# A change to a kernel

A Trainium2 kernel in raw Bass. Each change is traced through the code before it is run; then its result is given, and at the end why.

## The inputs

From the reference program:

~~~python
D_MODEL = 1024
BATCH = 1
SEQ = 256
DEPTH = 1
CTX_LEN = 256
GRID_W = 64
POOL_WINDOWS = (2, 4, 8, 16)
POOL_GROUPS = len(POOL_WINDOWS)
POOL_GROUP_DIM = 128
POOL_WIDTH = POOL_GROUPS * POOL_GROUP_DIM
GLA_HEADS = 4
GLA_DK = D_MODEL // 2
GLA_DV = D_MODEL
GLA_HK = GLA_DK // GLA_HEADS
GLA_HV = GLA_DV // GLA_HEADS
GLA_GATE_RANK = 16
GLA_GATE_NORMALIZER = 16.0
GLA_CHUNK = 64
N_BRANCHES = 2
IN_WIDTHS = (POOL_WIDTH, GLA_DK, GLA_DK, GLA_DV, GLA_DV, N_BRANCHES * D_MODEL, 2 * GLA_GATE_RANK)
IN_SPLITS = tuple(int(s) for s in np.cumsum(IN_WIDTHS)[:-1])
D_IN = int(sum(IN_WIDTHS))
N_GROUPS = 4
EXPERTS_PER_GROUP = 8
N_EXPERTS = N_GROUPS * EXPERTS_PER_GROUP
TOP_K_IN_GROUP = 2
D_EXPERT = D_MODEL // 2
MOD_CHUNKS = 6
EPS = 1e-6
DEPTH_2 = 2
HEAD_DIM = 64
N_MIXERS = 2
MOBA_HEADS = 16
MOBA_BLOCK = 256
MOBA_TOPK = 3
MOBA_Q_CHUNK = 32
DIL_GROUPS = ((128, 1), (512, 4), (2048, 16))
DIL_HEADS_PER_GROUP = 4
DIL_HEADS = DIL_HEADS_PER_GROUP * len(DIL_GROUPS)
def setup_inputs(seed=0):
    out = dict(first_inputs(seed))
    for name, value in second_inputs(seed + 1).items():
        if name != "x":
            out[name + "_2"] = value
    return out
def setup_inputs(seed=0):
    import zlib
    import numpy as np
    out = dict(_drawn_inputs(seed))
    spreads = {}
    factors = {'c_ctx': 3.33,
     'norm1_g': 3.456,
     'gla_a2_f': 3.613,
     'gla_a2_b': 3.747,
     'gla_onorm_g': 6.762,
     'pool_scale': 3.187,
     'router_grp_b': 64.0,
     'router_exp_b': 64.0,
     'norm2_g': 8.0}
    for name, (base, spread) in spreads.items():
        noise = np.random.default_rng([zlib.crc32(name.encode()), seed]).standard_normal(out[name].shape)
        drawn = base * np.exp(spread * noise) if base else spread * noise
        out[name] = jnp.asarray(drawn.astype(out[name].dtype))
    for name, factor in factors.items():
        out[name] = (out[name] * factor).astype(out[name].dtype)
    return out
~~~

## The kernel

This version passes the check below. Parts that the changes do not touch are left out, as marked.

~~~python
import numpy as np
import concourse.bass as bass
from concourse import mybir
from contextlib import ExitStack
P = 128
D = 1024
KT = D // P
T = 256
TT = T // P
CH = 64
NCH = T // CH
NH = 4
HV = 256
# ... lines 14 to 17 left out
NE, NG, EG = 32, 4, 8
DE = 512
FF = 4096
SLAB = 4096
HD = 64
# ... lines 23 to 26 left out
GATE_NORM = 16.0
NEG = -1e30
SLOTS = 32
CAP = SLOTS
SC_W = 384
def constants():
# ... lines 33 to 35 left out
    parts = {
# ... lines 37 to 43 left out
    for g, w in enumerate(WINDOWS):
        lo = np.clip(t % CH - w // 2, 0, CH)
        hi = np.clip(t % CH + w // 2, 0, CH)
        inside = chunk & (s % CH >= lo) & (s % CH < hi)
        parts[f"pool{g}"] = inside / (hi - lo) - (s == t)
    freq = (1.0 / (10000.0 ** (np.arange(0, HD, 2, dtype=np.float32) / HD))).astype(np.float32)
# ... lines 50 to 56 stand in the diff
    parts["desc8"] = np.broadcast_to(np.arange(8, 0, -1.0), (P, 8))
    at, cols, n = {}, [], 0
    for name, a in parts.items():
        a = np.asarray(a, np.float32)
        at[name] = (n, a.shape[1])
# ... lines 62 to 87 left out
EXPERTS_PER_TURN = 4
TURNS = NE // EXPERTS_PER_TURN
# ... lines 90 to 98 left out
def slab_plan():
    order = [("mod", s) for s in MODS]
# ... lines 101 to 105 left out
    for l in range(2):
        for i in range(len(PRODUCTS[l])):
            key = product_half(l, i)[:2]
# ... lines 109 to 112 left out
def bank_plan():
    order = [("vectors", 0, "V")]
# ... lines 115 to 135 left out
    order += [("u", 0, "A"), ("u", 1, "A"), ("g", 0, "A")]
    order += [("pool", i, "V") for i in range(2)] + [("g", 1, "A")] + [("y1", i, "V") for i in range(2)]
    order += [("g", i, "A") for i in range(2, 4)] + [("oT", i, "V") for i in range(4)]
# ... lines 139 to 147 stand in the diff
        order += [("xT", (2 * l + 1, i), "V") for i in range(4)]
        order += [(f"ff{l}", i, "A") for i in range(FF // 256)]
        if l == 0:
# ... lines 151 to 155 left out
RING, MOE_RING = 4, 6
# ... lines 157 to 164 left out
HALVES = [("w_in", s, u) for s in range(5, 11) for u in range(2)]
# ... lines 166 to 174 left out
HALF_AT = {key: n for n, key in enumerate(HALVES)}
# ... lines 176 to 190 left out
def build(nc, a, out):
# ... lines 192 to 196 left out
    AX = mybir.AxisListType
    ctx = ExitStack()
    with ctx:
        def sem(name):
            return ctx.enter_context(nc.semaphore(name))
        def sb(name, shape):
            return ctx.enter_context(nc.sbuf_tensor(name, shape, F32))
        NC = sum(w for _, w in CONST_AT.values())
        const = sb("const", [P, NC])
        def C(name):
            o, w = CONST_AT[name]
            return const[:, o:o + w]
        ident, ones = C("ident"), C("ones")
        K1 = 1024
        ARENA = 45 * K1 + 9 * SC_W
        arena_at = -(-nc.sbuf_base // 32) * 32
        slots_mem = sb("slots", [P, 16 * K1])
        arena = sb("arena", [P, ARENA - 16 * K1])
        def at(o, *dims):
            n = int(np.prod(dims))
            assert o + n <= ARENA
            names = " ".join(f"x{i}" for i in range(len(dims)))
            v = slots_mem[:, o:o + n] if o + n <= 16 * K1 else arena[:, o - 16 * K1:o - 16 * K1 + n]
            if len(dims) == 1:
                return v
            return v.rearrange(f"p ({names}) -> p {names}", **{f"x{i}": d for i, d in enumerate(dims)})
        slot = [at(SLAB * i, SLAB) for i in range(RING)] + [at((32 + 4 * i) * K1, SLAB) for i in range(MOE_RING - RING)]
        xT = at(16 * K1, KT, T)
        hT = at(18 * K1, KT, T)
# ... lines 226 to 247 left out
        osq = at(27 * K1 + 512, HV)
        mod_row = at(44 * K1, 2, 512)
        ez = [at(o * K1, 4, DK) for o in (20, 34)]
# ... lines 251 to 256 stand in the diff
        o_ = 26 * K1
        pick = at(o_, TT, EXPERTS_PER_TURN * SLOTS)
# ... lines 259 to 297 left out
        squared = [at(45 * K1 + 512, D), at(42 * K1, D)]
# ... lines 299 to 307 left out
        zhi = split_at("zhi", 18 * K1, KT, T)
        zlo = split_at("zlo", 20 * K1, KT, T)
        w_pool = at(45 * K1, POOLG, P)
# ... lines 311 to 317 stand in the diff
        mod = sb("mod", [P, 2 * KT, 2])
        scale1 = sb("scale1", [P, 2, KT])
        lsum = sb("lsum", [P, TT, 2])
        nmean = sb("nmean", [P, TT])
        lss = sb("lss", [P, TT])
        lstd = sb("lstd", [P, TT])
# ... lines 324 to 327 left out
        decay = sb("decay", [P, 2, NH, NCH])
        factor = sb("factor", [P, 2, NH, 6])
# ... lines 330 to 343 stand in the diff
        nmax = sb("nmax", [P, TT, MOBA_H])
        ssum = sb("ssum", [P, TT, MOBA_H])
# ... lines 346 to 349 left out
        OPENED = 2
        ring = ctx.enter_context(nc.psum_tensor("ring", [P, RB, 512], F32))
        acc = ctx.enter_context(nc.psum_tensor("acc", [P, TT, D], F32))
# ... lines 353 to 355 left out
        router_in = sem("router_weights_in")
# ... lines 357 to 361 left out
        used = sem("slab_used")
        bank_full = sem("bank_full")
        freed = {"V": sem("bank_freed_by_vector"), "A": sem("bank_freed_by_scalar")}
# ... lines 365 to 369 left out
        summed = sem("accumulated_half_done")
# ... lines 371 to 376 left out
        d_full = sem("dense_bank_full")
        d_act = sem("dense_scalar_done")
# ... lines 379 to 385 stand in the diff
        def freed_by(g):
            return freed[OWNER[g]], sum(o == OWNER[g] for o in OWNER[:g + 1])
        def moved(eng, name, i):
            eng.wait_ge(*freed_by(BANK_AT[name, i]))
# ... lines 390 to 398 left out
        def turn_moved(eng, it, kind, j, back=0):
# ... lines 400 to 404 left out
        def finished(h):
            name, s, u = HALVES[h]
            if h in SUMMED:
                return summed, SUMMED.index(h) + 1
            if h < MIXER_HALVES:
                mixer_use = {"gla_br": ("ygla", 2 * s + u), "w_in": ("g", 2 * (s - 5) + u) if s < 7 else ("gate", 2 * (s - 7) + u)}
                return bank_full, BANK_AT[mixer_use[name]] + 1
            l, i = int(name[-1]), 2 * s + u
            if name[:-1] == "qkv":
                return G["projected"], l * len(PRODUCTS[0]) + h - HALF_AT[name, 0, 0] + 1
            name = f"ff{l}"
            return bank_full, BANK_AT[name, i] + 1
# ... lines 417 to 462 left out
        def slab_freed(n):
            name, s = SLABS[n]
            if name == "moe":
                e, j = divmod(s, 3)
                turn, e = divmod(e, EXPERTS_PER_TURN)
# ... lines 468 to 501 left out
        def _(sp):
# ... lines 503 to 520 left out
            for (name, s), n in SLAB_AT.items():
                if (name, s) == ("w_in", 2):
                    sp.dma_start(w_lr[:, :, :], a["w_in"][0][:, 5632:5664].rearrange("(k p) n -> p k n", p=P)).then_inc(lr_in, 16)
                    for j in range(4):
                        d = "fb"[j % 2]
                        sp.dma_start(a2[32 * j:32 * j + RANK, :], a["gla_a2_" + d][0]).then_inc(lr_in, 16)
                        sp.dma_start(a2[32 * j + RANK:32 * j + RANK + 1, :], a["gla_ab_" + d]).then_inc(lr_in, 16)
                if (name, s) == ("w_in", 3):
                    sp.dma_start(const[:, P + 2:], a["consts"][:, P + 2:]).then_inc(consts_in, 16)
                if (name, s) == ("mod", 4):
                    sp.wait_ge(G["h_ready"], KT)
                    for j, dst in enumerate((bc_g1, bc_sh2, bc_gain2, bc_g2)):
                        spread(dst, a["b_mod"][0][(2 + j) * D:(3 + j) * D], bc_in)
                if (name, s) == ("mod", 6):
                    sp.dma_start(w_pool[:, :, :], a["pool_w"][0].rearrange("g c e -> c g e")).then_inc(pool_in, 16)
# ... lines 536 to 543 stand in the diff
                if (name, s) == ("w_in", 8):
                    sp.wait_ge(bank_full, BANK_AT["y1", 1] + 1)
# ... lines 546 to 548 left out
                if n == SLAB_AT["qkv0", 0] + RING:
                    sp.wait_ge(G["flag_ready"], 1)
                    with sp.If(sp.value_load(flag[0:1, 0:1]) > 0):
                        with sp.Fori(0, NE) as e:
                            sp.wait_ge(d_used, e + 1)
# ... lines 554 to 584 left out
        def _(act):
            n_step = [0]
            def link(ins):
                n_step[0] += 1
                ins.then_inc(a_step, 1)
                act.wait_ge(a_step, n_step[0])
            def take(name, i):
                act.wait_ge(bank_full, BANK_AT[name, i] + 1)
                return bank_of(name, i)
# ... lines 594 to 663 left out
            def value_tokens(i):
                s, j = divmod(i, 4)
                dst = (vx, vc)[j // 2]
# ... lines 667 to 724 left out
            for i in range(4):
                split_hi(12 + i + WB)
                act.wait_ge(G["z_ready"], i + 1)
                v = slice(2 * i, 2 * i + 2)
                act.activation(zhi[:, v, :], sq[:, v, :], ACT.Copy).then_inc(G["zhi_ready"], 1)
            for h in range(16 + WB, MIXER_HALVES):
                split_hi(h)
            def token_std(n, tt, src, dst, eps, bias=0.0):
                act.activation(dst, src, ACT.Square, bias=bias, accum_out=lss[:, tt:tt + 1]).then_inc(G["ssq_ready"], 1)
                act.wait_ge(G["ssq_ready"], TT * n + tt + 1)
                act.activation(lstd[:, tt:tt + 1], lss[:, tt:tt + 1], ACT.Sqrt, bias=oeps[:, eps:eps + 1], scale=1.0 / D).then_inc(G["lstd_ready"], 1)
# ... lines 736 to 755 stand in the diff
                    act.activation(dst, b, func).then_inc(freed["A"], 1)
                out_of("x", 0, xs[:, 0:4, :, :], turn_bank("x", 0).rearrange("p (k j s) -> p k j s", k=4, j=EXPERTS_PER_TURN))
# ... lines 758 to 761 left out
            act.wait_ge(G["flag_ready"], 1)
# ... lines 763 to 784 left out
            for l in range(2):
# ... lines 786 to 796 left out
                def exps(g, j):
# ... lines 798 to 800 left out
                    act.activation(sc[:, j, P:SC_W], sc[:, j, P:SC_W], ACT.Exp, bias=nmax[:, 1, h:h + 1],
                                   accum_out=ssum[:, 1, h:h + 1]).then_inc(G["exp_ready"], 1)
# ... lines 803 to 895 left out
        def _(dve):
            n_step = [0]
            def link(ins):
                n_step[0] += 1
                ins.then_inc(v_step, 1)
                dve.wait_ge(v_step, n_step[0])
            def take(name, i):
                dve.wait_ge(bank_full, BANK_AT[name, i] + 1)
                return bank_of(name, i)
            def split_lo(h):
# ... lines 906 to 908 left out
                dve.wait_ge(G["whi_ready"], h + 1)
                if rotates(h):
                    dve.tensor_tensor(in_half(lo, 0), of_half(raw, 0), in_half(hi.bitcast(F32), 0), ALU.subtract)
                    dve.tensor_tensor(in_half(lo, 1), of_half(raw, 1), in_half(hi.bitcast(F32), 1), ALU.subtract).then_inc(G["split_ready"], 1)
                else:
# ... lines 914 to 919 stand in the diff
                o = COL[name][0] + k
                return cols[:, o:o + n]
            b = take("vectors", 0)
            dve.tensor_copy(cols[:, :], b[:, 0:NVEC]).then_inc(freed["V"], 1)
            moved(dve, "vectors", 0)
            def mod_cols(s):
# ... lines 926 to 928 left out
                ins.then_inc(freed["V"], 1)
            def mod_bc(s):
                b = take("mod_bc", s)
                dst = (bc_g1, bc_sh2, bc_gain2, bc_g2)[s // 2 - 2][:, 512 * (s % 2):512 * (s % 2) + 512]
                if s == 4:
                    dve.wait_ge(bc_in, 16 * 4)
                dve.tensor_tensor(dst, b, dst, ALU.add).then_inc(freed["V"], 1)
# ... lines 936 to 940 left out
                    dve.tensor_scalar(src[:, tt, :], src[:, tt, :], nstd[:, TT * n + tt:TT * n + tt + 1], None, ALU.mult).then_inc(G["tn_ready"], 1)
# ... lines 942 to 944 left out
                dve.tensor_copy(xT[:, 4 * q:4 * q + 4, tt * P:(tt + 1) * P], b).then_inc(freed["V"], 1)
# ... lines 946 to 956 left out
                    dve.tensor_scalar(hT[:, kt, :], xT[:, kt, :], scale1[:, 0, kt:kt + 1], mod[:, kt, 0:1], ALU.mult, ALU.add).then_inc(G["h_ready"], 1)
# ... lines 958 to 967 left out
                    dve.tensor_scalar(L[:, 2 * j + tt, :], z_bank(j, tt), 0.0, None, ALU.min).then_inc(freed["V"] if tt == 0 else v_step, 1)
# ... lines 969 to 978 left out
                    dve.tensor_tensor(v, v, ez[half][:, 2 * (st % 2):2 * (st % 2) + 2, :], ALU.subtract).then_inc(G["L_ready"], 1)
# ... lines 980 to 998 left out
            def step(ins):
                ins.then_inc(v_step, 1)
                n_step[0] += 1
# ... lines 1002 to 1019 left out
                dve.tensor_tensor(dst, src, f.unsqueeze(3).to_broadcast([P, NH, f.shape[2], CH]), ALU.mult).then_inc(G["keys_ready"], 1)
# ... lines 1021 to 1027 left out
                dve.tensor_copy(full_[:, :, end, :], queries[:, :, end, :]).then_inc(G["keys_ready"], 1)
# ... lines 1029 to 1035 left out
            dve.tensor_tensor(hlo, hT, hhi.bitcast(F32), ALU.subtract).then_inc(G["hlo_ready"], 1)
# ... lines 1037 to 1045 left out
                    dve.tensor_copy(cross[:, h % 2, d, far], b[:, d, far]).then_inc(freed["V"], 1)
                dve.wait_ge(v_step, n_step[0])
                for k in range(2):
                    dve.tensor_tensor(cross[:, h % 2, k, P * k:P * k + P], diagonal[:, 0, k, :], diagonal[:, 1, k, :], ALU.add).then_inc(G["cross_ready"], 1)
# ... lines 1050 to 1057 left out
                dve.tensor_tensor(v, v, orstd[:, tt, :].unsqueeze(2).to_broadcast([P, NH, HV]), ALU.mult).then_inc(G["on_ready"], 1)
# ... lines 1059 to 1083 left out
                    dve.tensor_tensor(glo, gT, ghi.bitcast(F32), ALU.subtract).then_inc(G["glo_ready"], 1)
# ... lines 1085 to 1095 left out
                dve.tensor_tensor(zlo[:, v, :], sq[:, v, :], zhi[:, v, :].bitcast(F32), ALU.subtract).then_inc(G["zlo_ready"], 1)
# ... lines 1097 to 1104 left out
                dve.tensor_tensor(z, z, v, ALU.add).then_inc(G["z_ready"], 1)
# ... lines 1106 to 1110 left out
            def rstd(n, tt):
                dve.wait_ge(G["lstd_ready"], TT * n + tt + 1)
                link(dve.reciprocal(lrstd[:, tt:tt + 1], lstd[:, tt:tt + 1]))
            def summed_tile(n, tt):
                if tt == 0:
                    dve.wait_ge(acc_full, n + 1)
                else:
                    last = ("w_o", 1, 1) if n == 0 else HALVES[HALF_AT[f"ff_in{n // 2}", 0, 0] - 1] if n % 2 else (f"ff_out{n // 2 - 1}", FF // 512 - 1, 1)
                    dve.wait_ge(*finished(HALF_AT[last]))
# ... lines 1120 to 1210 stand in the diff
                out_of("x", 1, xs[:, 4:8, :, :], turn_bank("x", 1).rearrange("p (k j s) -> p k j s", k=4, j=EXPERTS_PER_TURN))
                out_of("w", 1, putT[:, 2:4, :], turn_bank("w", 1).rearrange("p (j t) -> p j t", j=2))
                for j in range(EXPERTS_PER_TURN):
                    out_of("up3", j, h3.rearrange("p (f r) -> p r f", f=4), turn_bank("up3", j).rearrange("p (r f) -> p r f", f=4))
                    dve.wait_ge(bank_full, turn_full(it, "t3", j))
                    turn_moved(dve, it, "t1", j)
                    b = turn_bank("t3", j).rearrange("p (k s) -> p k s", k=4)[:, :, 0:SLOTS]
                    dve.tensor_tensor(hidT, s1, b, ALU.mult).then_inc(freed["V"], 1)
                    for half_ in range(2):
# ... lines 1220 to 1225 stand in the diff
                dve.sem_inc(d_used, 1)
                with dve.Fori(0, NE) as e:
                    dve.wait_ge(d_used, e + 1)
                    dve.tensor_copy(dcol, over[:, :, bass.ds(e, 1)].to_broadcast([P, TT, P])).then_inc(G["dcol_ready"], 1)
                    dve.wait_ge(d_landed, e * 48 + 48)
                    w2 = dslab[2].rearrange("p (k n) -> p k n", k=4)
                    dve.tensor_tensor(w2, w2, bc_g2.unsqueeze(1).to_broadcast([P, 4, D]), ALU.mult).then_inc(d_vec, 1)
# ... lines 1233 to 1235 left out
                        dve.tensor_tensor(v, v, dcomb.unsqueeze(1).to_broadcast([P, 2, T]), ALU.mult).then_inc(G["dsilu_scaled"], 1)
# ... lines 1237 to 1249 left out
                dve.tensor_tensor(xlo[:, 4 * q:4 * q + 4, tt * P:(tt + 1) * P], b, v, ALU.subtract).then_inc(freed["V"], 1)
# ... lines 1251 to 1254 left out
                    dve.scalar_tensor_tensor(hres[:, tt, f], acc[:, tt, f], lrstd[:, tt:tt + 1], fin_g[:, f], ALU.mult, ALU.mult).then_inc(G["ht_ready"], 1)
# ... lines 1256 to 1259 left out
            def layer_norm(n, rows_, landing):
                def residual(tt):
                    if tt == 0:
                        summed_tile(n, 0)
                    for q, f in enumerate(half):
# ... lines 1265 to 1268 left out
                        step(dve.scalar_tensor_tensor(rsum_[:, tt, f], hres[:, tt, f], ALPHA, acc[:, tt, f], ALU.mult, ALU.add,
                                                      accum_out=lsum[:, tt, q:q + 1]))
# ... lines 1271 to 1292 left out
            for l in range(2):
                h0 = HALF_AT[f"qkv{l}", 0, 0]
                ct, st = (C(n).unsqueeze(1).to_broadcast([P, 2, T]) for n in ("cos", "sin"))
                def rotary(i):
# ... lines 1297 to 1303 left out
                    dst = rot[:, "qk".index(kind), :, :]
                    scale = HD ** -0.5 if kind == "q" else 1.0
                    dve.scalar_tensor_tensor(by_cos, b, scale, ct, ALU.mult, ALU.mult)
                    dve.scalar_tensor_tensor(by_sin, b, scale, st, ALU.mult, ALU.mult).then_inc(G["rope_read"], 1)
                    dve.wait_ge(*rotated_by(l, i))
                    dve.tensor_tensor(dst[:, 0, :], by_cos[:, 0, :], by_sin[:, 1, :], ALU.subtract)
                    dve.tensor_tensor(dst[:, 1, :], by_cos[:, 1, :], by_sin[:, 0, :], ALU.add).then_inc(G["rot_ready"], 1)
# ... lines 1311 to 1315 left out
                    dve.tensor_tensor(sc[:, j, :], ring[:, j, 0:SC_W], masks[:, g if l else 0, :], ALU.add).then_inc(G["masked"], 1)
# ... lines 1317 to 1320 left out
                    dve.tensor_reduce(nmax[:, 1, h:h + 1], sc[:, j, P:SC_W], AX.X, ALU.max, negate=True).then_inc(G["max_ready"], 1)
# ... lines 1322 to 1331 left out
                    dve.tensor_tensor(by_head(att[:, g % 3, :, :]), src, f, ALU.mult).then_inc(G["scaled_ready"], 1)
# ... lines 1333 to 1344 left out
                    dve.tensor_tensor(attlo[:, v, :], b, atthi[:, v, :].bitcast(F32), ALU.subtract).then_inc(G["attlo_ready"], 1)
# ... lines 1346 to 1392 left out
                    dve.tensor_tensor(grouped(f12), over_groups(least[:, :, :]), grouped(n12), ALU.subtract).then_inc(G["share_diff"], 1)
# ... lines 1394 to 1420 left out
                    dve.tensor_tensor(v, v, v, ALU.mult).then_inc(G["hid_ready"], 1)
# ... lines 1422 to 1426 left out
                    dve.tensor_copy(hi, v3).then_inc(G["hid_ready"], 1)
                    dve.wait_ge(G["hid_ready"], 3 * c + 2)
                    dve.tensor_tensor(hidlo[:, i % HB, :, :], v3, hi.bitcast(F32), ALU.subtract).then_inc(G["hid_ready"], 1)
# ... lines 1430 to 1438 left out
        def _(pe):
            def bank(name, i):
                g = BANK_AT[name, i]
                if g >= RB:
                    pe.wait_ge(*freed_by(g - RB))
                return bank_of(name, i)
# ... lines 1445 to 1448 left out
            def full(ins):
                ins.then_inc(bank_full, 1)
            def done(ins):
                ins.then_inc(used, 1)
            def turn(name, i, src, tt, q):
                b = bank(name, i)
                for j in range(4):
                    kt = 4 * q + j
                    ins = pe.transpose(b[:, j * P:(j + 1) * P], src[:, tt, kt * P:(kt + 1) * P], ident)
                full(ins)
# ... lines 1459 to 1539 left out
            def t_half(h, hi, lo, k0, first, last, f0, tiles=(0, 1), ready=None):
                wh, wl = weights(h)
                ks, w = wh.shape[1], wh.shape[2]
                for tt in tiles:
                    t_ = slice(tt * P, (tt + 1) * P)
                    for k in range(ks):
                        if ready and tt == 0:
                            ready(k0 + k)
                        for j in range(w // 512):
                            o, c = acc[:, tt, f0 + 512 * j:f0 + 512 * j + 512], slice(512 * j, 512 * j + 512)
                            pe.matmul(o, hi[:, k0 + k, t_], wh[:, k, c], start=(first and k == 0), stop=False, skip_group_check=True)
                            pe.matmul(o, hi[:, k0 + k, t_], wl[:, k, c], start=False, stop=False, skip_group_check=True)
                            ins = pe.matmul(o, lo[:, k0 + k, t_], wh[:, k, c], start=False, stop=(last and k == ks - 1), skip_group_check=True)
                    if tt == 0 and last and f0 + w == D:
                        ins.then_inc(acc_full, 1)
                return ins
            def summed_slabs(name, hi, lo, ks, ready=None):
                h = HALF_AT[name, 0, 0]
                for i in range(4):
                    s, u = divmod(i, 2)
                    t_half(h + i, hi, lo, ks // 2 * u, u == 0, u == 1, 512 * s, ready=ready if s == 0 else None).then_inc(summed, 1)
            def turned_tokens(n, src, name="xT"):
                for i in range(4):
                    tt, q = divmod(i, 2)
                    pe.wait_ge(G["ht_ready"], 4 * n + i + 1)
                    b = bank(name, (n - 1, i) if name == "xT" else i)
                    for j in range(4):
                        ins = pe.transpose(b[:, j * P:(j + 1) * P], src[:, tt, (4 * q + j) * P:(4 * q + j + 1) * P], ident)
                    full(ins)
# ... lines 1569 to 1659 left out
            def read_out(h):
# ... lines 1661 to 1664 left out
                for tt in range(TT):
                    bo, t_ = b[:, tt * HV:(tt + 1) * HV], slice(tt * P, (tt + 1) * P)
# ... lines 1667 to 1716 left out
            for i in range(4):
                ins = fmajor(bank("ypool", i), w, y1, 2 * i * P, 2, ks=POOLG)
                full(ins)
# ... lines 1720 to 1749 stand in the diff
                    g = TURN_AT[kind, j] - RB
                    prev = TURN[g]
                    turn_moved(pe, it, prev[0], prev[1], back=int(g < 0))
                    return turn_bank(kind, j)
                def t_slab(j, part, k, w):
# ... lines 1755 to 1761 stand in the diff
                        for tt in range(TT):
                            f = (4 * q + kt) * P
                            ins = pe.matmul(b[:, kt * P:(kt + 1) * P], ttok[:, tt, f:f + P], pick[:, tt, :], start=(tt == 0), stop=(tt == 1))
                    full(ins)
                pe.wait_ge(G["put_ready"], it * 8 + 8)
# ... lines 1767 to 2016 left out
~~~

## The check

Each version is built for the chip and then run in the instruction-level simulator with its race detector on. The run must end, and the outputs must be finite and agree with the reference within bounds. A version can fail by a data race, a semaphore race, a deadlock, NaN or inf, wrong values, a read of memory that it has not written, or a refusal by the build. The simulator fills memory that was never written with NaN and refuses most reads of bytes that still belong to an earlier tile.

## Change 1, to the kernel above

~~~diff
--- before.py
+++ after.py
@@ -50,7 +50,7 @@
     ang = np.arange(T, dtype=np.float32)[:, None] * freq[None, :]
     parts["cos"] = np.tile(np.cos(ang).astype(np.float32).T, (4, 1))
     parts["sin"] = np.tile(np.sin(ang).astype(np.float32).T, (4, 1))
-    parts["slot"] = np.broadcast_to(t % SLOTS, (P, P))
+    parts["slot"] = np.broadcast_to(t % SLOTS + 1, (P, P))
     parts["fold"] = (s % SLOTS) == (t % SLOTS)
     parts["selb"] = np.broadcast_to((s[:, :1] % 32 == 0) * 1.0, (P, P))
     parts["desc4"] = np.broadcast_to(np.arange(4, 0, -1.0), (P, 4))
@@ -139,9 +139,10 @@
     order += [("gate", i, "A") for i in range(8)]
     order += [("ypool", i, "V") for i in range(4)]
     order += [("ygla", i, "V") for i in range(4)]
-    order += [("hT", i, "A") for i in range(4)]
-    order += [("router", 0, "V")]
-    order += [("rank", 0, "V")]
+    for tt in range(TT):
+        order += [("hT", 2 * tt, "A"), ("hT", 2 * tt + 1, "A"), ("router", tt, "A")]
+    order += [("logits", 0, "V")]
+    order += [("rank", 0, "V"), ("count", 0, "V")]
     order += [("moe", (turn, kind, j), o) for turn in range(TURNS) for kind, j, o in TURN]
     order += [("xT", (0, i), "V") for i in range(4)]
     for l in range(2):
@@ -251,6 +252,10 @@
         bc_g1, bc_sh2, bc_n2 = (at(o * K1, D) for o in (16, 17, 26))
         bc_gain2, bc_g2 = (at(ARENA - o * K1, D) for o in (1, 2))
         xres = at(22 * K1, TT, D)
+        lgT = at(24 * K1, T)
+        eq, key, one, two, next_ = (at(24 * K1 + 512 + TT * NE * i, TT, NG, EG) for i in range(5))
+        m1, m2, km, geq, gkey, grp, gdiff, gexp, drop, w1_, w2_ = (at(25 * K1 + TT * NG * i, TT, NG) for i in range(11))
+        gm, gkm, gsum = (at(25 * K1 + 128 + TT * i, TT) for i in range(3))
         tmp = at(28 * K1, TT, D)
         h2tok = at(30 * K1, TT, D)
         ttok = at(20 * K1, TT, D)
@@ -311,7 +316,7 @@
         w_lr = at(45 * K1 + 512, KT, 2 * RANK)
         w_rt = at(45 * K1 + 768, KT, NG + NE)
         a2 = at(42 * K1, DK)
-        rb = sb("rb", [1, NG + NE])
+        rb = sb("rb", [NG + NE, 1])
         rows = sb("rows", [P, P])
         cols = sb("cols", [P, NVEC])
         scol = at(45 * K1 + 1056, KT, 32)
@@ -330,14 +335,9 @@
         oss = sb("oss", [P, TT, NH])
         orstd = sb("orstd", [P, TT, NH])
         oeps = sb("eps", [P, 2])
-        lg = sb("lg", [P, TT, NG + NE])
-        r4 = sb("r4", [P, 4, TT, NG])
-        r8 = sb("r8", [P, 6, TT, EG])
-        r1 = sb("r1", [P, 12, TT])
-        r32 = sb("r32", [P, TT, NG, EG])
-        comb = sb("comb", [P, TT, NE])
+        comb = sb("comb", [P, TT, NE + EXPERTS_PER_TURN])
         chosen = sb("chosen", [P, TT, NE])
-        pos = sb("pos", [P, TT, NE])
+        pos = sb("pos", [P, TT, NE + EXPERTS_PER_TURN])
         over = sb("over", [P, TT, NE])
         n_over = sb("n_over", [P, 2])
         flag = ctx.enter_context(nc.sbuf_tensor("flag", [P, 1], mybir.dt.int32))
@@ -379,7 +379,7 @@
         d_vec = sem("dense_hidden_ready")
         v_step = sem("vector_step")
         a_step = sem("scalar_step")
-        names = "x1_ready ssq_ready lstd_ready centred_sum ht_ready hid_ready hhi_ready hlo_ready ghi_ready glo_ready zhi_ready zlo_ready abs_ready L_ready lr_ones whi_ready split_ready xhi_ready xlo_ready atthi_ready chosen_ready flag_ready pick_ready put_ready dcol_ready dsilu_scaled scol_zero scol_ready square_ready nstd_ready tn_ready mod_ready c_ready z2_ready exp1_ready lr_part keys_ready cross_ready h_ready ez_ready ostd_ready on_ready z_ready lg_diff rexp_ready comb_ready out_stored eps_ready ttok_ready projected rope_read rot_ready value_ready scored masked max_ready exp_ready turned_done pT_ready weighted_done att_ready share_diff share_exp scaled_ready crossed_done attlo_ready".split()
+        names = "x1_ready ssq_ready lstd_ready centred_sum ht_ready hid_ready hhi_ready hlo_ready ghi_ready glo_ready zhi_ready zlo_ready abs_ready L_ready lr_ones whi_ready split_ready xhi_ready xlo_ready atthi_ready chosen_ready flag_ready pick_ready put_ready dcol_ready dsilu_scaled scol_zero scol_ready square_ready nstd_ready tn_ready mod_ready c_ready z2_ready exp1_ready lr_part keys_ready cross_ready h_ready ez_ready ostd_ready on_ready z_ready lg_diff rexp_ready comb_ready ssq_half out_stored eps_ready ttok_ready projected rope_read rot_ready value_ready scored masked max_ready exp_ready turned_done pT_ready weighted_done att_ready share_diff share_exp scaled_ready crossed_done attlo_ready".split()
         G = {n: sem(n) for n in names}
         def bank_of(name, i):
             return ring[:, BANK_AT[name, i] % RB, :]
@@ -536,8 +536,8 @@
                 if (name, s) == ("w_in", 0):
                     sp.dma_start(w_rt[:, :, 0:NG], a["router_grp_w"][0].rearrange("(k p) n -> p k n", p=P)).then_inc(router_in, 16)
                     sp.dma_start(w_rt[:, :, NG:], a["router_exp_w"][0].rearrange("(k p) n -> p k n", p=P)).then_inc(router_in, 16)
-                    sp.dma_start(rb[0:1, 0:NG], a["router_grp_b"]).then_inc(router_in, 16)
-                    sp.dma_start(rb[0:1, NG:], a["router_exp_b"]).then_inc(router_in, 16)
+                    sp.dma_start(rb[0:NG, :], a["router_grp_b"].rearrange("o n -> n o")).then_inc(router_in, 16)
+                    sp.dma_start(rb[NG:NG + NE, :], a["router_exp_b"].rearrange("o n -> n o")).then_inc(router_in, 16)
                 if (name, s) == ("gla_br", 1):
                     sp.wait_ge(bank_full, BANK_AT["gate", 7] + 1)
                     sp.dma_start(xres, a["x"][0].rearrange("(a p) n -> p a n", p=P)).then_inc(x_again, 16)
@@ -736,20 +736,44 @@
             def square_roots():
                 act.activation(nstd[:, 0:1], oeps[:, 0:1], ACT.Sqrt)
             square_roots()
-            for tt in range(TT):
-                act.wait_ge(G["x1_ready"], tt + 1)
-                token_std(0, tt, xres[:, tt, :], squared[1], 0)
-            for i in range(4):
+            def residual_square(tt, q, n):
+                f = slice(512 * q, 512 * q + 512)
+                act.wait_ge(G["x1_ready"], n)
+                act.activation(at((42 + tt) * K1, D)[:, f], xres[:, tt, f], ACT.Square, accum_out=lsum[:, tt, q:q + 1]).then_inc(G["ssq_half"], 1)
+            def residual_std(tt):
+                act.wait_ge(G["ssq_half"], tt + 3)
+                act.activation(lss[:, tt:tt + 1], lsum[:, tt, 0:1], ACT.Identity, bias=lsum[:, tt, 1:2]).then_inc(G["ssq_ready"], 1)
+                act.wait_ge(G["ssq_ready"], tt + 1)
+                act.activation(lstd[:, tt:tt + 1], lss[:, tt:tt + 1], ACT.Sqrt, bias=oeps[:, 0:1], scale=1.0 / D).then_inc(G["lstd_ready"], 1)
+            def h_turned(i):
                 tt, q = divmod(i, 2)
                 b = take("hT", i).rearrange("p (k t) -> p k t", k=4)
                 act.activation(hT[:, 4 * q:4 * q + 4, tt * P:(tt + 1) * P], b, ACT.Copy).then_inc(freed["A"], 1)
-            for tt in range(TT):
+            def logits_out(tt):
+                b = take("router", tt)[0:NG + NE, 0:P]
+                act.activation(lgT[0:NG + NE, tt * P:(tt + 1) * P], b, ACT.Identity, bias=rb[:, 0:1]).then_inc(freed["A"], 1)
+            def token_rows(tt):
                 dst = ttok[:, tt, :].rearrange("p (k r) -> p r k", k=KT)
                 act.activation(dst, h2tok[:, tt, :].rearrange("p (r k) -> p r k", k=KT), ACT.Copy).then_inc(G["ttok_ready"], 1)
+            residual_square(0, 0, 1)
+            residual_square(1, 0, 2)
+            residual_square(0, 1, 3)
+            residual_std(0)
+            h_turned(0)
+            h_turned(1)
+            residual_square(1, 1, 4)
+            residual_std(1)
+            act.wait_ge(router_in, 16 * 4)
+            logits_out(0)
+            h_turned(2)
+            h_turned(3)
+            logits_out(1)
+            token_rows(0)
+            token_rows(1)
             act.wait_ge(G["lg_diff"], 1)
-            act.activation(r4[:, 1, :, :], r4[:, 0, :, :], ACT.Exp).then_inc(G["rexp_ready"], 1)
+            act.activation(gexp, gdiff, ACT.Exp).then_inc(G["rexp_ready"], 1)
             act.wait_ge(G["lg_diff"], 2)
-            act.activation(r1[:, 6, :], r1[:, 5, :], ACT.Exp).then_inc(G["rexp_ready"], 1)
+            act.activation(drop, m2, ACT.Exp).then_inc(G["rexp_ready"], 1)
             with act.Fori(0, TURNS) as it:
                 def out_of(kind, j, dst, b, func=ACT.Copy):
                     act.wait_ge(bank_full, turn_full(it, kind, j))
@@ -914,6 +938,8 @@
                     dve.tensor_tensor(lo, raw, hi.bitcast(F32), ALU.subtract).then_inc(G["split_ready"], 1)
             dve.memset(lrT, 1.0).then_inc(G["lr_ones"], 1)
             dve.memset(scol[:, :, :], 0.0).then_inc(G["scol_zero"], 1)
+            dve.memset(pos[:, :, NE:], 0.0)
+            dve.memset(comb[:, :, NE:], 0.0)
             dve.memset(oeps[:, 0:1], EPS)
             dve.memset(oeps[:, 1:2], LN_EPS).then_inc(G["eps_ready"], 1)
             def col(name, k, n=1):
@@ -1120,91 +1146,95 @@
             half = [slice(512 * q, 512 * q + 512) for q in range(2)]
             moved(dve, "mod_bc", 11)
             dve.wait_ge(x_again, 16)
-            for tt in range(TT):
-                summed_tile(0, tt)
-                for f in half:
-                    step(dve.tensor_tensor(tmp[:, tt, f], acc[:, tt, f], bc_g1[:, f], ALU.mult))
-                dve.wait_ge(v_step, n_step[0])
-                dve.tensor_tensor(xres[:, tt, :], tmp[:, tt, :], xres[:, tt, :], ALU.add).then_inc(G["x1_ready"], 1)
-                dve.wait_ge(G["x1_ready"], tt + 1)
-                link(dve.tensor_tensor(tmp[:, tt, :], xres[:, tt, :], bc_gain2, ALU.mult))
+            def residual_of_mixer(tt, q):
+                f = half[q]
+                link(dve.tensor_tensor(tmp[:, tt, f], acc[:, tt, f], bc_g1[:, f], ALU.mult))
+                dve.tensor_tensor(xres[:, tt, f], tmp[:, tt, f], xres[:, tt, f], ALU.add).then_inc(G["x1_ready"], 1)
+            def gained(tt, q, n):
+                dve.wait_ge(G["x1_ready"], n)
+                step(dve.tensor_tensor(tmp[:, tt, half[q]], xres[:, tt, half[q]], bc_gain2[:, half[q]], ALU.mult))
+            def normed(tt):
                 rstd(0, tt)
                 for f in half:
                     dve.scalar_tensor_tensor(h2tok[:, tt, f], tmp[:, tt, f], lrstd[:, tt:tt + 1], bc_sh2[:, f], ALU.mult, ALU.add).then_inc(G["ht_ready"], 1)
-            b = take("router", 0)[:, 0:TT * (NG + NE)].rearrange("p (a n) -> p a n", a=TT)
-            ins = dve.tensor_copy(lg[:, :, :], b)
-            ins.then_inc(freed["V"], 1)
-            moved(dve, "router", 0)
-            def bc(ap, n):
-                return ap.unsqueeze(2).to_broadcast([P, TT, n])
-            def first_max(vals, n, m, eq, key, km):
-                link(dve.tensor_reduce(m, vals, AX.X, ALU.max))
-                link(dve.tensor_tensor(eq, vals, bc(m, n), ALU.is_equal))
-                d = C(f"desc{n}").unsqueeze(1).to_broadcast([P, TT, n])
-                link(dve.tensor_tensor(key, eq, d, ALU.mult))
-                link(dve.tensor_reduce(km, key, AX.X, ALU.max))
-                link(dve.tensor_tensor(eq, d, bc(km, n), ALU.is_equal))
-            lgg = lg[:, :, 0:NG]
-            first_max(lgg, NG, r1[:, 0, :], r4[:, 2, :, :], r4[:, 3, :, :], r1[:, 1, :])
-            dve.tensor_tensor(r4[:, 0, :, :], lgg, bc(r1[:, 0, :], NG), ALU.subtract).then_inc(G["lg_diff"], 1)
-            grp = r4[:, 2, :, :]
-            lge = lg[:, :, NG:].rearrange("p a (g e) -> p a g e", g=NG)
-            for tt in range(TT):
-                link(dve.tensor_tensor(r32[:, tt, :, :], lge[:, tt, :, :], grp[:, tt, :].unsqueeze(2).to_broadcast([P, NG, EG]), ALU.mult))
-            ing = r8[:, 0, :, :]
-            for tt in range(TT):
-                link(dve.tensor_reduce(ing[:, tt, :], r32[:, tt, :, :].rearrange("p g e -> p e g"), AX.X, ALU.add))
-            one, two = r8[:, 1, :, :], r8[:, 2, :, :]
-            def by_group(dst, tt, in_group, then):
-                dve.tensor_tensor(dst[:, tt, :].rearrange("p (g e) -> p g e", g=NG), in_group[:, tt, :].unsqueeze(1).to_broadcast([P, NG, EG]),
-                                  grp[:, tt, :].unsqueeze(2).to_broadcast([P, NG, EG]), ALU.mult).then_inc(then, 1)
-            first_max(ing, EG, r1[:, 2, :], one, r8[:, 3, :, :], r1[:, 3, :])
-            link(dve.scalar_tensor_tensor(r8[:, 4, :, :], one, -3.0e38, ing, ALU.mult, ALU.add))
-            first_max(r8[:, 4, :, :], EG, r1[:, 4, :], two, r8[:, 3, :, :], r1[:, 3, :])
-            dve.tensor_tensor(r1[:, 5, :], r1[:, 4, :], r1[:, 2, :], ALU.subtract).then_inc(G["lg_diff"], 1)
-            both = r8[:, 5, :, :]
-            link(dve.tensor_tensor(both, one, two, ALU.add))
-            link(dve.tensor_scalar(both, both, GATE_NORM, None, ALU.mult))
-            for tt in range(TT):
-                by_group(chosen, tt, both, G["chosen_ready"])
-            dve.wait_ge(G["rexp_ready"], 2)
-            link(dve.tensor_reduce(r1[:, 7, :], r4[:, 1, :, :], AX.X, ALU.add))
-            link(dve.scalar_tensor_tensor(r1[:, 8, :], r1[:, 6, :], 1.0, r1[:, 7, :], ALU.add, ALU.mult))
-            link(dve.reciprocal(r1[:, 9, :], r1[:, 8, :]))
-            link(dve.tensor_tensor(r1[:, 10, :], r1[:, 9, :], r1[:, 6, :], ALU.mult))
-            link(dve.tensor_tensor(one, one, bc(r1[:, 9, :], EG), ALU.mult))
-            link(dve.tensor_tensor(two, two, bc(r1[:, 10, :], EG), ALU.mult))
-            link(dve.tensor_tensor(one, one, two, ALU.add))
-            for tt in range(TT):
-                by_group(comb, tt, one, G["comb_ready"])
-            b = take("rank", 0)
-            rank = b[:, 0:TT * NE].rearrange("p (a e) -> p a e", a=TT)
-            dve.wait_ge(G["chosen_ready"], 2)
-            dve.wait_ge(G["comb_ready"], 2)
-            link(dve.tensor_reduce(n_over[:, 0:1], b[:, TT * NE:(TT + 1) * NE], AX.X, ALU.max))
-            link(dve.tensor_scalar(chosen[:, :, :], chosen[:, :, :], 1.0 / GATE_NORM, None, ALU.mult))
-            ins = dve.scalar_tensor_tensor(pos[:, :, :], rank, 1.0, chosen[:, :, :], ALU.add, ALU.mult)
-            ins.then_inc(freed["V"], 1)
-            moved(dve, "rank", 0)
-            link(dve.tensor_scalar(pos[:, :, :], pos[:, :, :], 1.0, None, ALU.subtract))
-            link(dve.tensor_scalar(over[:, :, :], pos[:, :, :], float(CAP), None, ALU.is_ge))
-            link(dve.scalar_tensor_tensor(pos[:, :, :], over[:, :, :], -float(2 * T), pos[:, :, :], ALU.mult, ALU.add))
-            link(dve.tensor_tensor(over[:, :, :], over[:, :, :], comb[:, :, :], ALU.mult))
-            dve.tensor_scalar(flag[:, :], n_over[:, 0:1], float(CAP), None, ALU.is_gt).then_inc(G["flag_ready"], 1)
+            dve.wait_ge(*finished(HALF_AT["w_o", 0, 1]))
+            residual_of_mixer(0, 0)
+            residual_of_mixer(1, 0)
+            gained(0, 0, 1)
+            gained(1, 0, 2)
+            summed_tile(0, 0)
+            residual_of_mixer(0, 1)
+            gained(0, 1, 3)
+            normed(0)
+            summed_tile(0, 1)
+            residual_of_mixer(1, 1)
+            gained(1, 1, 4)
+            normed(1)
+            b = take("logits", 0)[:, 0:TT * (NG + NE)].rearrange("p (a n) -> p a n", a=TT)
+            lgg = b[:, :, 0:NG]
+            lge = b[:, :, NG:].rearrange("p a (g e) -> p a g e", g=NG)
+            def of_groups(v):
+                return v.unsqueeze(3).to_broadcast([P, TT, NG, EG])
+            def of_tiles(v):
+                return v.unsqueeze(2).to_broadcast([P, TT, NG])
+            first8 = C("desc8").unsqueeze(1).unsqueeze(1).to_broadcast([P, TT, NG, EG])
+            first4 = C("desc4").unsqueeze(1).to_broadcast([P, TT, NG])
+            step(dve.tensor_reduce(m1, lge, AX.X, ALU.max))
+            link(dve.tensor_reduce(gm, lgg, AX.X, ALU.max))
+            step(dve.tensor_tensor(eq, lge, of_groups(m1), ALU.is_equal))
+            dve.tensor_tensor(gdiff, lgg, of_tiles(gm), ALU.subtract).then_inc(G["lg_diff"], 1)
+            link(dve.tensor_tensor(geq, lgg, of_tiles(gm), ALU.is_equal))
+            step(dve.tensor_tensor(key, eq, first8, ALU.mult))
+            link(dve.tensor_tensor(gkey, geq, first4, ALU.mult))
+            step(dve.tensor_reduce(km, key, AX.X, ALU.max))
+            link(dve.tensor_reduce(gkm, gkey, AX.X, ALU.max))
+            step(dve.tensor_tensor(one, first8, of_groups(km), ALU.is_equal))
+            link(dve.tensor_tensor(grp, first4, of_tiles(gkm), ALU.is_equal))
+            dve.scalar_tensor_tensor(next_, one, -3.0e38, lge, ALU.mult, ALU.add).then_inc(freed["V"], 1)
+            moved(dve, "logits", 0)
+            link(dve.tensor_reduce(m2, next_, AX.X, ALU.max))
+            link(dve.tensor_tensor(eq, next_, of_groups(m2), ALU.is_equal))
+            link(dve.tensor_tensor(key, eq, first8, ALU.mult))
+            link(dve.tensor_reduce(km, key, AX.X, ALU.max))
+            link(dve.tensor_tensor(two, first8, of_groups(km), ALU.is_equal))
+            link(dve.tensor_tensor(eq, one, two, ALU.add))
+            by_group = "p a (g e) -> p a g e"
+            dve.tensor_tensor(chosen[:, :, :].rearrange(by_group, g=NG), eq, of_groups(grp), ALU.mult).then_inc(G["chosen_ready"], 1)
+            dve.tensor_tensor(m2, m2, m1, ALU.subtract).then_inc(G["lg_diff"], 1)
             slot_row = C("slot")
-            dve.wait_ge(G["flag_ready"], 1)
-            overflow = dve.value_load(flag[0:1, 0:1])
-            with dve.Fori(0, TURNS) as it:
-                for j in range(EXPERTS_PER_TURN):
-                    for tt in range(TT):
-                        e_ = bass.ds(it * EXPERTS_PER_TURN + j, 1)
-                        dve.tensor_scalar(pick[:, tt, SLOTS * j:SLOTS * (j + 1)], slot_row[:, 0:SLOTS], pos[:, tt, e_], None,
-                                          ALU.is_equal).then_inc(G["pick_ready"], 1)
+            def picked(it):
+                slots = slot_row[:, 0:SLOTS].unsqueeze(1).unsqueeze(1).to_broadcast([P, TT, EXPERTS_PER_TURN, SLOTS])
+                at_ = pos[:, :, bass.ds(it * EXPERTS_PER_TURN, EXPERTS_PER_TURN)].unsqueeze(3).to_broadcast([P, TT, EXPERTS_PER_TURN, SLOTS])
+                dve.tensor_tensor(pick.rearrange("p a (j s) -> p a j s", s=SLOTS), slots, at_, ALU.is_equal).then_inc(G["pick_ready"], 1)
+            def weighed(it):
                 for j in range(EXPERTS_PER_TURN):
                     for tt in range(TT):
                         e_ = bass.ds(it * EXPERTS_PER_TURN + j, 1)
                         dve.tensor_scalar(put[:, j, tt, :], slot_row, pos[:, tt, e_], comb[:, tt, e_], ALU.is_equal,
                                           ALU.mult).then_inc(G["put_ready"], 1)
+            rank = take("rank", 0)[:, 0:TT * NE].rearrange("p (a e) -> p a e", a=TT)
+            dve.wait_ge(G["chosen_ready"], 1)
+            dve.tensor_tensor(pos[:, :, 0:NE], rank, chosen[:, :, :], ALU.mult).then_inc(freed["V"], 1)
+            moved(dve, "rank", 0)
+            picked(0)
+            dve.wait_ge(G["rexp_ready"], 2)
+            link(dve.tensor_reduce(gsum, gexp, AX.X, ALU.add))
+            link(dve.scalar_tensor_tensor(w1_, drop, 1.0, of_tiles(gsum), ALU.add, ALU.mult))
+            link(dve.reciprocal(w1_, w1_))
+            link(dve.tensor_tensor(w2_, w1_, drop, ALU.mult))
+            step(dve.tensor_tensor(one, one, of_groups(w1_), ALU.mult))
+            link(dve.tensor_tensor(two, two, of_groups(w2_), ALU.mult))
+            link(dve.tensor_tensor(one, one, two, ALU.add))
+            dve.tensor_tensor(comb[:, :, 0:NE].rearrange(by_group, g=NG), one, of_groups(grp), ALU.mult).then_inc(G["comb_ready"], 1)
+            dve.wait_ge(G["comb_ready"], 1)
+            weighed(0)
+            step(dve.scalar_tensor_tensor(over[:, :, :], pos[:, :, 0:NE], float(CAP), comb[:, :, 0:NE], ALU.is_gt, ALU.mult))
+            dve.tensor_reduce(n_over[:, 0:1], take("count", 0)[:, 0:NE], AX.X, ALU.max).then_inc(freed["V"], 1)
+            moved(dve, "count", 0)
+            dve.tensor_scalar(flag[:, :], n_over[:, 0:1], float(CAP), None, ALU.is_gt).then_inc(G["flag_ready"], 1)
+            dve.wait_ge(G["flag_ready"], 1)
+            overflow = dve.value_load(flag[0:1, 0:1])
+            with dve.Fori(0, TURNS) as it:
                 def out_of(kind, j, dst, b):
                     dve.wait_ge(bank_full, turn_full(it, kind, j))
                     dve.tensor_copy(dst, b).then_inc(freed["V"], 1)
@@ -1220,6 +1250,9 @@
                         dve.wait_ge(bank_full, turn_full(it, f"down{half_}", j))
                         f = slice(512 * half_, 512 * half_ + 512)
                         dve.tensor_tensor(ys[:, f], turn_bank(f"down{half_}", j), bc_g2[:, f], ALU.mult).then_inc(freed["V"], 1)
+                    if j == 0:
+                        picked(it + 1)
+                        weighed(it + 1)
             dve.wait_ge(used0, NE)
             with dve.If(overflow > 0):
                 dve.wait_ge(used, OPENED + NE)
@@ -1720,30 +1753,57 @@
             pe.wait_ge(G["glo_ready"], 1)
             for i in range(4):
                 f_half(bank("ygla", i), 12 + i, ghi, glo)
-            summed_slabs("w_o", zhi, zlo, KT, ready=lambda kt: pe.wait_ge(G["zlo_ready"], kt // 2 + 1))
-            turned_tokens(0, h2tok, "hT")
-            moved(pe, "hT", 3)
-            pe.wait_ge(router_in, 16 * 4)
-            b = bank("router", 0)
-            for tt in range(TT):
-                br = b[:, tt * (NG + NE):(tt + 1) * (NG + NE)]
-                for kt in range(KT):
-                    pe.matmul(br, hT[:, kt, tt * P:(tt + 1) * P], w_rt[:, kt, :], start=(kt == 0), stop=False)
-                ins = pe.matmul(br, ones[0:1, :], rb[0:1, :], start=False, stop=True)
-            full(ins)
-            for tt in range(TT):
+            def z_ready(kt):
+                pe.wait_ge(G["zlo_ready"], kt // 2 + 1)
+            h = HALF_AT["w_o", 0, 0]
+            for i in range(2):
+                t_half(h + i, zhi, zlo, KT // 2 * i, i == 0, i == 1, 0, ready=z_ready).then_inc(summed, 1)
+            for i in range(2):
+                t_half(h + 2 + i, zhi, zlo, KT // 2 * i, i == 0, i == 1, 512, tiles=(0,))
+            for i in range(2):
+                t_half(h + 2 + i, zhi, zlo, KT // 2 * i, i == 0, i == 1, 512, tiles=(1,)).then_inc(summed, 1)
+            def opened(tt):
                 for f in range(0, D, 512):
                     ins = pe.matmul(acc[:, tt, f:f + 512], ident, xres[:, tt, f:f + 512], start=True, stop=False, skip_group_check=True)
-            ins.then_inc(used, OPENED)
-            pe.wait_ge(G["chosen_ready"], 2)
+                ins.then_inc(used, 1)
+            def turned_tile(i):
+                pe.wait_ge(G["ht_ready"], i + 1)
+                turn("hT", i, h2tok, *divmod(i, 2))
+            def routed(tt, q):
+                moved(pe, "hT", 2 * tt + q)
+                for kt in range(4 * q, 4 * q + 4):
+                    t_ = slice(tt * P, (tt + 1) * P)
+                    ins = pe.matmul(bank_of("router", tt)[0:NG + NE, 0:P], w_rt[:, kt, :], hT[:, kt, t_], start=(kt == 0), stop=(kt == KT - 1))
+                return ins
+            turned_tile(0)
+            turned_tile(1)
+            pe.wait_ge(G["x1_ready"], 3)
+            opened(0)
+            pe.wait_ge(router_in, 16 * 4)
+            for tt in range(TT):
+                if tt:
+                    turned_tile(2)
+                    turned_tile(3)
+                bank("router", tt)
+                routed(tt, 0)
+                full(routed(tt, 1))
+            b = bank("logits", 0)
+            for tt in range(TT):
+                moved(pe, "router", tt)
+                o = tt * (NG + NE)
+                ins = pe.transpose(b[:, o:o + NG + NE], lgT[0:NG + NE, tt * P:(tt + 1) * P], ident[0:NG + NE, 0:NG + NE])
+            full(ins)
+            pe.wait_ge(G["x1_ready"], 4)
+            opened(1)
+            pe.wait_ge(G["chosen_ready"], 1)
             b = bank("rank", 0)
-            pe.matmul(b[:, 0:NE], C("pre"), chosen[:, 0, :], start=True, stop=True)
-            pe.matmul(b[:, NE:2 * NE], C("pre"), chosen[:, 1, :], start=True, stop=False)
-            pe.matmul(b[:, NE:2 * NE], C("all"), chosen[:, 0, :], start=False, stop=True)
-            pe.matmul(b[:, 2 * NE:3 * NE], C("all"), chosen[:, 0, :], start=True, stop=False)
-            full(pe.matmul(b[:, 2 * NE:3 * NE], C("all"), chosen[:, 1, :], start=False, stop=True))
+            pe.matmul(b[:, 0:NE], C("upto"), chosen[:, 0, :], start=True, stop=True)
+            pe.matmul(b[:, NE:2 * NE], C("upto"), chosen[:, 1, :], start=True, stop=False)
+            full(pe.matmul(b[:, NE:2 * NE], ones, chosen[:, 0, :], start=False, stop=True))
+            b = bank("count", 0)
+            pe.matmul(b[:, 0:NE], ones, chosen[:, 0, :], start=True, stop=False)
+            full(pe.matmul(b[:, 0:NE], ones, chosen[:, 1, :], start=False, stop=True))
             s0 = SLAB_AT["moe", 0]
-            moved(pe, "rank", 0)
             pe.wait_ge(G["ttok_ready"], 2)
             with pe.Fori(0, TURNS) as it:
                 def t_bank(kind, j):
@@ -1755,7 +1815,7 @@
                     n = s0 + 3 * j + part
                     pe.wait_ge(landed[SLOT_OF[n]], it * (16 * 3 * EXPERTS_PER_TURN // MOE_RING) + 16 * NTH[n])
                     return view(n, k, w)
-                pe.wait_ge(G["pick_ready"], it * 8 + 8)
+                pe.wait_ge(G["pick_ready"], it + 1)
                 for q in range(2):
                     b = t_bank("x", q)
                     for kt in range(4):
~~~

### Trace

1. The diff, hunk by hunk.
- `parts["slot"]`: values 1..32 instead of 0..31.
- `bank_plan`: hT0, hT1, router0, hT2, hT3, router1 (all A), logits, rank, count (V).
- Arena: routing scratch at 24K and 25K; `rb` becomes [36,1]; `comb` and `pos` become 36 wide; the `r*` and `lg` tensors go.
- `ssq_half` is added; the rb DMAs put one bias per partition.
- ScalarE: half-row squares, logits evacuation, new Exp operands.
- VectorE: two memsets, half-row residual, batched routing, `picked` and `weighed` ahead of the loop and inside it at `j == 0`.
- PE: w_o split by column half and tile, transposed router product, new rank and count banks, `pick_ready` at `it + 1`.

2. w_o counts. Halves 0 and 1 run both tiles at f0=0 and raise `summed` to 1, 2. The `tiles=(0,)` pass has f0+w = 512+512 = D on its last half, so `acc_full` becomes 1. The `tiles=(1,)` pass raises `summed` to 3, 4. `finished(HALF_AT["w_o", 0, 1])` waits for 2 and `summed_tile(0, 1)` for 4. Both match, and each instruction carries one increment.

3. Can splitting deadlock on weight buffers? Half 19 must be resident before half 18's tile 1 raises `summed` to 3. With two or more buffers, split 19 needs at most finished(17) = 2, already reached. WB is in left-out lines; only WB = 1 would cycle, and nothing printed indicates it.

4. PSUM during the residual. VectorE reads `acc[:, 0, 0:512]` and `acc[:, 1, 0:512]` after `summed` 2, while PE writes the 512..1023 columns. Each 512 fp32 is a separate 2 KiB bank; the Trainium skill's PSUM page makes a collision a matter of bank × quadrant, so these are apart. `opened(0)` overwrites acc tile 0 only after `x1_ready` 3, whose producer follows a `link` on the acc read; `opened(1)` waits for 4. `used` gains 1 per call, outside the f loop: 2 = OPENED.

5. `x1_ready` order on VectorE: (0,0)=1, (1,0)=2, (0,1)=3, (1,1)=4. ScalarE asks for 1, 2, 3, then 4. `residual_std(0)` waits for `ssq_half` 3, after (0,0), (1,0), (0,1); `residual_std(1)` waits for 4. `ssq_ready` reaches 1, 2, as the later `TT * n + tt + 1` needs. `rstd` links, covering the `gained` steps before tmp is read.

6. Ring banks: acc takes 8 KiB of 16 KiB, so at most four remain; take RB = 4. Relative indexes: hT0=0, hT1=1, router0=2, hT2=3, hT3=4, router1=5, logits=6, rank=7, count=8. PE fills in that order. ScalarE frees hT0, hT1, router0, hT2, hT3, router1, the A order of the plan. VectorE frees logits (`next_`), rank (`pos`), count. Logits reuses router0's bank, rank hT2's, count hT3's; each `bank()` waits.

7. A cycle between engines? ScalarE reaches `logits_out(0)` after `residual_std(1)`, which needs `x1_ready` 4, hence `summed` 4 and `lstd_ready` 1, which ScalarE has already posted in `residual_std(0)`. PE fills router0 after hT0 and hT1 leave, then waits `ht_ready` 3, which needs `lstd_ready` 2, already posted before `logits_out(0)`. No cycle.

8. Overlays: zhi is 18K–20K under hT, zlo 20K–22K under ttok. hT is written after the hT0 bank is full; the TensorE page has matmuls completing in program order, and every w_o matmul precedes that transpose. lgT and scratch use 24K to 25K+134, between xres (ends 24K) and pick (26K). The new square target at 43K–44K has its neighbours partly left out; the printed a2 and mod_row begin at 42K and 44K. It cannot be settled further.

9. Router shapes: stationary w_rt[:, kt, :] is 128×36, moving hT 128×128, output [36,128]. Bias rb is [36,1], with `router_in` 64 awaited on ScalarE before its first read and on PE. The transpose gives [128,36] at o=0 and 36, after `moved(pe, "router", tt)`.

10. Routing dependencies: `m1` by step, `gm` by link, so both are complete before `eq` and `geq`. Each later step, `over` apart, is followed by a link before use. `next_` is awaited by `moved`. `lg_diff` 1 is gdiff, 2 is m2 minus m1. Weights: w1 = 1/((1+drop)·gsum), w2 = w1·drop, masked by grp; these equal the old r1 formulas. Each VectorE operation has at most one PSUM input. `next_` has three free dims in scalar_tensor_tensor; the Trainium skill does not say whether that layout takes them.

11. Positions: chosen is now 1, not 16. Inclusive rank × chosen gives 1..n for chosen and 0 otherwise; slots 1..32 never match 0 or above 32. `over` is pos > 32, old zero-based ≥ 32. `ones` is P wide, for `ones[0:1, :]` formerly produced 128 partitions. "upto" is defined in left-out lines; it must be an unscaled inclusive triangle.

12. Loop: `picked(0)` makes `pick_ready` 1, `weighed(0)` makes `put_ready` 8. Turn 0 waits for 1 and 8; turn 3 for 4 and 32; turn 7 for 8 and 64. In turn 7 the extra call reads columns 32..35, zeroed by the memsets in the 36-wide tensors. May pick or put be overwritten early? At j == 0 VectorE has passed x1 and w1 and even down banks, and PE completes in order, so their readers are finished.

13. Removed `moved(pe, "rank", 0)`: turn 0's first two banks were router1's (awaited by PE) and logits's; `pick_ready` 1 follows logits and rank being freed. The fourth bank is count's, guarded by `turn_moved(..., back=int(g < 0))` through TURN[-1]. The last evacuation printed per expert is a down bank freed on V, so the wait should reach count's V total; the helper's body is left out.

14. `over` and `n_over` follow `comb_ready` and the count bank; `moved(dve, "count", 0)` closes n_over before flag reads it. Earlier VectorE memsets are completed long before through the linked chain.

15. Weighing: no certain fault appears. Unseen points are "upto", WB, RB, 43K and turn 0's bank guard. The riskiest new access is the mid-turn rewrite of pick and put, closed by `dve.wait_ge(bank_full, turn_full(it, kind, j))` in `out_of`. The forecast is a pass.

Verdict before the run: it passes the check (chance of passing: 69 in 100).

### Result

The version passed the check. It also gave the right result on a Trainium2 chip.

## Why change 1 passed

A near version failed with a data race:

~~~text
PsumBankConflict: PSUM bank conflict (core 0): DVE READ(ring) and the earlier PE WRITE(ring) both use PSUM bank 1, partitions 0-31, and nothing orders them: the earlier instruction is PE instruction #1470 and engine DVE is only synchronized with PE instructions through #1468.
Prior Instruction I-4700 :  PE Matmult out=[dt.float32@ring_set+576:[[2048, 128], [1, 32]]] in=[dt.float32@chosen_set+32:[[64, 128], [1, 32]], dt.float32@const_set+130:[[2574, 128], [1, 128]]] start_tensor_calc=False stop_tensor_calc=True tile_size=(128, 128) tile_position=(0, 0)  update:S[bank_full]++1
[cut]
~~~

From that version to this one (the hunks that bear on the fault; one other is left out):

~~~diff
--- before.py
+++ after.py
@@ -143,5 +143,5 @@
         order += [("hT", 2 * tt, "A"), ("hT", 2 * tt + 1, "A"), ("router", tt, "A")]
     order += [("logits", 0, "V")]
-    order += [("rank", 0, "V")]
+    order += [("rank", 0, "V"), ("count", 0, "V")]
     order += [("moe", (turn, kind, j), o) for turn in range(TURNS) for kind, j, o in TURN]
     order += [("xT", (0, i), "V") for i in range(4)]
@@ -1213,8 +1213,8 @@
                         dve.tensor_scalar(put[:, j, tt, :], slot_row, pos[:, tt, e_], comb[:, tt, e_], ALU.is_equal,
                                           ALU.mult).then_inc(G["put_ready"], 1)
-            rank = bank_of("rank", 0)
-            dve.wait_ge(G["ranked"], 1)
+            rank = take("rank", 0)[:, 0:TT * NE].rearrange("p (a e) -> p a e", a=TT)
             dve.wait_ge(G["chosen_ready"], 1)
-            link(dve.tensor_tensor(pos[:, :, 0:NE], rank[:, 0:TT * NE].rearrange("p (a e) -> p a e", a=TT), chosen[:, :, :], ALU.mult))
+            dve.tensor_tensor(pos[:, :, 0:NE], rank, chosen[:, :, :], ALU.mult).then_inc(freed["V"], 1)
+            moved(dve, "rank", 0)
             picked(0)
             dve.wait_ge(G["rexp_ready"], 2)
@@ -1230,7 +1230,6 @@
             weighed(0)
             step(dve.scalar_tensor_tensor(over[:, :, :], pos[:, :, 0:NE], float(CAP), comb[:, :, 0:NE], ALU.is_gt, ALU.mult))
-            b = take("rank", 0)
-            dve.tensor_reduce(n_over[:, 0:1], b[:, TT * NE:(TT + 1) * NE], AX.X, ALU.max).then_inc(freed["V"], 1)
-            moved(dve, "rank", 0)
+            dve.tensor_reduce(n_over[:, 0:1], take("count", 0)[:, 0:NE], AX.X, ALU.max).then_inc(freed["V"], 1)
+            moved(dve, "count", 0)
             dve.tensor_scalar(flag[:, :], n_over[:, 0:1], float(CAP), None, ALU.is_gt).then_inc(G["flag_ready"], 1)
             dve.wait_ge(G["flag_ready"], 1)
@@ -1801,7 +1800,8 @@
             pe.matmul(b[:, 0:NE], C("upto"), chosen[:, 0, :], start=True, stop=True)
             pe.matmul(b[:, NE:2 * NE], C("upto"), chosen[:, 1, :], start=True, stop=False)
-            pe.matmul(b[:, NE:2 * NE], ones, chosen[:, 0, :], start=False, stop=True).then_inc(G["ranked"], 1)
-            pe.matmul(b[:, 2 * NE:3 * NE], ones, chosen[:, 0, :], start=True, stop=False)
-            full(pe.matmul(b[:, 2 * NE:3 * NE], ones, chosen[:, 1, :], start=False, stop=True))
+            full(pe.matmul(b[:, NE:2 * NE], ones, chosen[:, 0, :], start=False, stop=True))
+            b = bank("count", 0)
+            pe.matmul(b[:, 0:NE], ones, chosen[:, 0, :], start=True, stop=False)
+            full(pe.matmul(b[:, 0:NE], ones, chosen[:, 1, :], start=False, stop=True))
             s0 = SLAB_AT["moe", 0]
             pe.wait_ge(G["ttok_ready"], 2)
~~~

The easiest place to break is VectorE reading `rank` while PE is still counting. In the passing kernel `take("rank", 0)` waits for the `full(...)` on the third `upto`/`ones` matmul, the last write to that bank. The two count matmuls go to `bank("count", 0)`, the next ring slot. The `pos` product can therefore overlap them without sharing a bank.

The near version put the counts in columns `2 * NE:3 * NE` of the rank bank and let VectorE in on `ranked`, raised two matmuls earlier. Its message names the pair. The write is at `ring_set+576`, which is 512 + 64: bank 1, column 64 = `2 * NE`, with `chosen_set+32` as input, so it is the last count matmul (#1470). VectorE was synchronized only through #1468, the matmul carrying `ranked`. The read is the `pos` product, which followed that wait. The columns are disjoint, but the bank and the partitions are the same.

The deciding rule is in the message and on the skill page on PSUM: two engines may not access one bank in the same 32-partition quadrant at once, whatever the addresses. The 2048-element partition step also shows four ring banks, so relative slots 7 and 8 are different banks.

The trace in hindsight. Step 6 came closest to deciding it: rank and count get slots 7 and 8, each behind its own `bank()` wait. It did not ask whether VectorE reads rank while PE counts. Step 4 applied the bank × quadrant rule to `acc` only, and step 15 named the pick and put rewrite as the riskiest access. Step 6's assumed RB = 4 is confirmed by the near message's partition step of 2048.

Steps 3 (WB), 8 (43K), 11 ("upto") and 13 (`turn_moved`) rested on left-out lines. The simulator pass and the right result settle them for this run, together with step 10's doubt about the operand layout of `next_`.

To carry over. When a wait is moved to an earlier matmul so that VectorE can read part of a PSUM bank sooner, check that no later matmul still writes other columns of that bank in the same quadrants. If one does, give it another bank.
